# A change to a kernel

A Trainium2 kernel in Tile. Each change is traced through the code before it is run; then its result is given, and at the end why.

## The inputs

From the reference program:

~~~python
D_MODEL = 2048
BATCH = 1
SEQ = 256
DEPTH = 1
DEC_BATCH = 8
DEC_SEQ = 1
PAST_LEN = 2048
PAGE_SIZE = 128
D_MIX = D_MODEL
D_A = D_MIX // 2
D_B = D_MIX - D_A
H_A = 4
DK = D_A // H_A
DV = D_A // H_A
G_B = 8
CONV_W = 3
D_FF = 5504
CHUNK = 64
GATE_CAP = 15.0
EPS = 1e-6
D_IN_TOT = 4 * D_A + 2 * H_A + 3 * D_B
kernel_name = "hymba_mlstm_shortconv_macaron_step"
_drawn_inputs = setup_inputs
def setup_inputs(seed: int = 0) -> dict:
    key = jax.random.key(seed)
    ks = iter(jax.random.split(key, 32))
    f32 = jnp.float32
    def nrm(shape, scale):
        return jax.random.normal(next(ks), shape, f32) * scale
    def gain(shape):
        return 1.0 + nrm(shape, 0.05)
    b_in = jax.random.normal(next(ks), (DEPTH, H_A), f32) * 0.1
    b_fg = 3.0 + jax.random.normal(next(ks), (DEPTH, H_A), f32) * 0.1
    return {
        "x_prompt": nrm((BATCH, SEQ, D_MODEL), 1.0),
        "x_sample": nrm((DEC_BATCH, DEC_SEQ, D_MODEL), 1.0),
        "state_mlstm_C": nrm((DEPTH, DEC_BATCH, H_A, DK, DV), 0.1),
        "state_mlstm_n": nrm((DEPTH, DEC_BATCH, H_A, DK), 0.1),
        "state_mlstm_m": nrm((DEPTH, DEC_BATCH, H_A), 1.0),
        "state_conv": nrm((DEPTH, DEC_BATCH, CONV_W - 1, D_B), 1.0),
        "norm_ffn1": gain((DEPTH, D_MODEL)),
        "ffn1_gate": nrm((DEPTH, D_MODEL, D_FF), D_MODEL ** -0.5),
        "ffn1_up": nrm((DEPTH, D_MODEL, D_FF), D_MODEL ** -0.5),
        "ffn1_down": nrm((DEPTH, D_FF, D_MODEL), D_FF ** -0.5),
        "norm_mix": gain((DEPTH, D_MODEL)),
        "w_in": nrm((DEPTH, D_MODEL, D_IN_TOT), D_MODEL ** -0.5),
        "b_gates": jnp.concatenate([b_in, b_fg], axis=-1),
        "conv_w": nrm((DEPTH, CONV_W, D_B), CONV_W ** -0.5),
        "conv_b": nrm((DEPTH, D_B), 0.02),
        "norm_mlstm": gain((DEPTH, D_A)),
        "norm_conv": gain((DEPTH, D_B)),
        "w_out": nrm((DEPTH, D_MIX, D_MODEL), D_MIX ** -0.5),
        "norm_ffn2": gain((DEPTH, D_MODEL)),
        "ffn2_gate": nrm((DEPTH, D_MODEL, D_FF), D_MODEL ** -0.5),
        "ffn2_up": nrm((DEPTH, D_MODEL, D_FF), D_MODEL ** -0.5),
        "ffn2_down": nrm((DEPTH, D_FF, D_MODEL), D_FF ** -0.5),
        "norm_final": gain((D_MODEL,)),
    }
def setup_inputs(seed=0):
    import zlib
    import numpy as np
    out = dict(_drawn_inputs(seed))
    spreads = {}
    factors = {'conv_b': 4.82, 'norm_mlstm': 3.775, 'norm_ffn2': 3.65}
    for name, (base, spread) in spreads.items():
        noise = np.random.default_rng([zlib.crc32(name.encode()), seed]).standard_normal(out[name].shape)
        drawn = base * np.exp(spread * noise) if base else spread * noise
        out[name] = __import__('jax').numpy.asarray(drawn.astype(out[name].dtype))
    for name, factor in factors.items():
        out[name] = (out[name] * factor).astype(out[name].dtype)
    return out
~~~

## The kernel

This version passes the check below. Parts that the changes do not touch are left out, as marked.

~~~python
from contextlib import ExitStack
import concourse.bass as bass
import concourse.tile as tile
from concourse import mybir
from concourse.masks import make_identity
from concourse._compat import with_exitstack
F32 = mybir.dt.float32
F32R = mybir.dt.float32r
AF = mybir.ActivationFunctionType
ALU = mybir.AluOpType
D = 2048
KB = D // 128
SEQ = 256
NS = 8
T = SEQ + NS
DFF = 5504
NFB = DFF // 128
HALVES = (range(0, 22), range(22, NFB))
DA = 1024
NH = 4
HD = 256
EPS = 1e-6
CAP = 15.0
RS = {n: (2.0 * n) ** (-1.0 / 3.0) for n in (D, HD, 128)}
WK = 8
AHEAD = 3
WARM = 8
FIRST = [(0, 1), (1, 1)] + [(k, 2) for k in range(2, KB, 2)]
V_N1, V_MIX, V_N2, V_FIN = 0, 16, 32, 48
V_ML, V_NC, V_CB, V_CW = 64, 72, 80, 88
NV = 112
Q, K, V, O, GB, GC, XC = (8 * i for i in range(7))
def head_blocks(hd):
    return [p + 2 * hd + i for p in (Q, K, V) for i in range(2)]
def conv_blocks(cb):
    return [GC + cb, XC + cb, GB + cb]
MIX_ORDER = "h0 c0 c1 h1 c2 c3 h2 c4 c5 h3 c6 c7 o0 o1 o2 o3 o4 o5 o6 o7".split()
def mix_blocks(item):
    n = int(item[1])
    return {"h": head_blocks, "c": conv_blocks, "o": lambda ob: [O + ob]}[item[0]](n)
def weight_plan(a):
    plan = []
    def add(key, src, n, m=128):
        parts = -(-n // WK)
        cut = [n * i // parts for i in range(parts + 1)]
        for k0, k1 in zip(cut, cut[1:]):
            plan.append((key, src[:, k0:k1, :], k1 - k0, m, False))
    def ffn(layer, first):
        gu, d = a[f"w{layer}gu"], a[f"w{layer}d"]
        for half, blocks in enumerate(HALVES):
            for j in blocks:
                if j >= first:
                    add((layer, "g", j), gu[j, 0], KB)
                    add((layer, "u", j), gu[j, 1], KB)
            for db in range(KB):
                b0, b1 = blocks[0], blocks[-1] + 1
                add((layer, "d", half, db), d[db][:, b0:b1, :], b1 - b0)
    four = a["w1gu"][0:2].rearrange("j g p k m -> p (j g) k m")
    for k0, n in FIRST:
        plan.append(("four", four[:, :, k0 : k0 + n, :], 4 * n, 128, True))
    ffn("1", 2)
    add("gates", a["wg"], KB, 64)
    for item in MIX_ORDER:
        for b in mix_blocks(item):
            add(("in", b), a["win"][b], KB)
    for db in range(KB):
        add(("out", db), a["wout"][db], KB)
    ffn("2", 0)
    return plan
@with_exitstack
def hymba_step(ctx: ExitStack, tc: tile.TileContext, a: dict):
    nc = tc.nc
    PSUM = bass.MemoryType.PSUM
    const = ctx.enter_context(tc.tile_pool(name="const", bufs=1))
    hpool = ctx.enter_context(tc.tile_pool(name="hpool", bufs=1))
    xpool = ctx.enter_context(tc.tile_pool(name="xpool", bufs=1))
    wpool = ctx.enter_context(tc.tile_pool(name="wpool", bufs=3))
    tmp = ctx.enter_context(tc.tile_pool(name="tmp", bufs=2))
    psum = ctx.enter_context(tc.tile_pool(name="psum", bufs=4, space=PSUM))
    vecs = const.tile([128, NV], F32, name="vecs")
    h = []
    hpair = []
    for kb in range(0, KB, 2):
        t = hpool.tile([128, 2, T], F32, name=f"h{kb}", tag=f"h{kb}")
        hpair.append(t)
        h += [t[:, 0, :], t[:, 1, :]]
    bg = const.tile([64, 1], F32, name="bg")
    nc.gpsimd.dma_start(bg, a["bg"])
    ctx.enter_context(tc.manual_schedule())
    nc.scalar.dma_start(h[0], a["xt"][:, 0, :])
    nc.scalar.dma_start(vecs, a["vecs"])
    ones = const.tile([128, 128], F32, name="ones")
    nc.vector.memset(ones, 1.0)
    warm = const.tile([128, 1], F32, name="warm")
    nc.vector.memset(warm, 0.0)
    nc.scalar.copy(warm, warm)
    for _ in range(WARM):
        idle = psum.tile([128, 512], F32, tag="ps", name="idle", bufs=8)
        nc.tensor.matmul(idle[:, :128], ones, ones, start=True, stop=True)
    zeros = const.tile([128, SEQ], F32, name="zeros")
    nc.vector.memset(zeros, 0.0)
    eps = {}
    for n, s in RS.items():
        eps[n] = const.tile([128, 1], F32, name=f"eps{n}")
        nc.vector.memset(eps[n], EPS / (s * s))
    ident = const.tile([128, 128], F32, name="ident")
    make_identity(nc, ident)
    plan = weight_plan(a)
    ready = []
    def fetch():
        if not plan:
            return
        key, src, n, m, four = plan.pop(0)
        raw = wpool.tile([128, WK, 128], F32, tag="wraw", name="wraw", bufs=4)[:, :n, :m]
        dst = raw.rearrange("p (f k) m -> p f k m", f=4) if four else raw
        nc.sync.dma_start(dst, src)
        hi = wpool.tile([128, WK, 128], F32R, tag="whi", name="whi", bufs=AHEAD + 1)
        nc.scalar.copy(hi[:, :n, :m], raw)
        lo = wpool.tile([128, WK, 128], F32R, tag="wlo", name="wlo", bufs=AHEAD + 1)
        nc.vector.tensor_tensor(
            lo[:, :n, :m], raw, hi[:, :n, :m].bitcast(F32), op=ALU.subtract
        )
        ready.append((key, hi, lo, n))
    seq, agenda = [0], {}
    def at(delta, fn, *args):
        agenda.setdefault(int(seq[0]) + delta, []).append((fn, args))
    def tick(step=None):
        if step is None:
            seq[0] = int(seq[0]) + 1
        else:
            seq[0] += step
        for fn, args in agenda.pop(seq[0], []):
            fn(*args)
    def bank():
        return psum.tile([128, 512], F32, tag="ps", name="ps", bufs=8)
    def three(ps, wh, wl, xk, first, last):
        nc.tensor.matmul(ps, wh, xk[:, 0, :], start=first, stop=False)
        nc.tensor.matmul(ps, wh, xk[:, 1, :], start=False, stop=False)
        nc.tensor.matmul(ps, wl, xk[:, 0, :], start=False, stop=last)
    def product(key, x, order, m=128):
        tick()
        ps = bank()[:m, :T]
        k, half = 0, 0.5
        while k < len(order):
            while plan and len(ready) < AHEAD:
                fetch()
            got, hi, lo, n = ready.pop(0)
            assert got == key, (got, key)
            for i in range(n):
                three(
                    ps, hi[:, i, :m], lo[:, i, :m], x[order[k]], k == 0, k == len(order) - 1
                )
                k += 1
            fetch()
            tick(half)
            half = 0
        return ps
    def products4(x, ahead):
        ps = [bank()[:, :T] for _ in range(4)]
        ahead(FIRST[0])
        fetch()
        for g, (k0, n) in enumerate(FIRST):
            if g + 1 < len(FIRST):
                ahead(FIRST[g + 1])
                fetch()
            else:
                while len(ready) < AHEAD + 1:
                    fetch()
            _, hi, lo, _ = ready.pop(0)
            for k in range(n):
                for j in range(4):
                    three(
                        ps[j], hi[:, n * j + k, :], lo[:, n * j + k, :], x[k0 + k],
                        k0 + k == 0, k0 + k == KB - 1,
                    )
        return ps
    def t264(tag, bufs=2, p=128):
        return tmp.tile([p, T], F32, tag=tag, name=tag, bufs=bufs)
    def split(dst, src, gain=None):
        if gain is None:
            nc.scalar.copy(dst[:, 0, :], src)
            nc.vector.tensor_tensor(
                dst[:, 1, :], src, dst[:, 0, :].bitcast(F32), op=ALU.subtract
            )
        else:
            nc.scalar.activation(dst[:, 0, :], src, AF.Copy, scale=gain)
            nc.vector.scalar_tensor_tensor(
                dst[:, 1, :], src, gain, dst[:, 0, :].bitcast(F32),
                op0=ALU.mult, op1=ALU.subtract,
            )
    def rsqrt(out, ssum, n, later=False):
        s = RS[n]
        y = t264("rs_y", 1)
        w = ssum.shape[-1]
        nc.scalar.activation(
            y[:, :w], ssum, AF.Abs_reciprocal_sqrt, bias=eps[n], scale=1.0 / (n * s * s)
        )
        def newton():
            q = t264("rs_q", 1)
            nc.vector.scalar_tensor_tensor(
                q[:, :w], y[:, :w], -1.0, y[:, :w], op0=ALU.mult, op1=ALU.mult
            )
            nc.vector.scalar_tensor_tensor(
                q[:, :w], ssum, n * EPS, q[:, :w], op0=ALU.add, op1=ALU.mult
            )
            nc.vector.scalar_tensor_tensor(
                out, q[:, :w], 3.0 * n * s * s, y[:, :w], op0=ALU.add, op1=ALU.mult
            )
        if later:
            return newton
        newton()
    def column_sums(*src):
        ps = bank()[:, : src[0].shape[-1]]
        for i, s in enumerate(src):
            nc.tensor.matmul(ps, ones, s, start=(i == 0), stop=(i == len(src) - 1))
        return ps
    class Norm:
        def __init__(self, tag, col):
            self.tag, self.col, self.x, self.acc = tag, col, [None] * KB, None
        def block(self, kb, by_act=False):
            self.cut(kb)
            self.square(kb, by_act)
        def cut(self, kb):
            x = xpool.tile([128, 2, T], F32R, tag=f"x{kb}", name=f"x{self.tag}{kb}")
            split(x, h[kb], vecs[:, self.col + kb : self.col + kb + 1])
            self.x[kb] = x
            return x
        def square(self, kb, by_act=False):
            new = self.acc is None
            sq = t264("acc", 1) if new else t264("sq")
            if by_act:
                nc.scalar.activation(sq, h[kb], AF.Square)
            else:
                nc.gpsimd.tensor_tensor(sq, h[kb], h[kb], op=ALU.mult)
            if new:
                self.acc = sq
            else:
                nc.gpsimd.tensor_tensor(self.acc, self.acc, sq, op=ALU.add)
        def finish(self, *rest):
            self.r = t264("rstd", 1)
            rsqrt(self.r, column_sums(self.acc, *rest), D)
    def ffn(layer, norm, done, start=None):
        with tc.tile_pool(name=f"act_{norm.tag}", bufs=1) as apool:
            first = True
            for half, blocks in enumerate(HALVES):
                act = {}
                for i, j in enumerate(blocks):
                    if start is not None and j < 2:
                        if j == 0:
                            ps4 = start()
                        pg, pu = ps4[2 * j : 2 * j + 2]
                    else:
                        pg = product((layer, "g", j), norm.x, range(KB))
                        pu = None
                    if first:
                        norm.finish()
                        first = False
                    zg = t264("ta")
                    nc.vector.tensor_tensor(zg, pg, norm.r, op=ALU.mult)
                    sg = t264("tb")
                    nc.scalar.activation(sg, zg, AF.Silu)
                    if pu is None:
                        pu = product((layer, "u", j), norm.x, range(KB))
                    zu = t264("tc")
                    nc.vector.tensor_tensor(zu, pu, norm.r, op=ALU.mult)
                    nc.vector.tensor_tensor(zu, zu, sg, op=ALU.mult)
                    t = apool.tile([128, 2, T], F32R, tag=f"a{i}", name=f"a{i}")
                    split(t, zu)
                    act[j] = t
                for db in range(KB):
                    ps = product((layer, "d", half, db), act, list(blocks))
                    nc.vector.scalar_tensor_tensor(
                        h[db], ps, 0.5, h[db], op0=ALU.mult, op1=ALU.add
                    )
                    if half == 1:
                        done(db)
    n1 = Norm("1", V_N1)
    def ahead(part):
        k0, n = part
        if k0:
            nc.sync.dma_start(
                hpair[k0 // 2][:, k0 % 2 : k0 % 2 + n, :], a["xt"][:, k0 : k0 + n, :]
            )
        for kb in range(k0, k0 + n):
            n1.block(kb, kb % 2 == 0)
    nm = Norm("m", V_MIX)
    ffn("1", n1, nm.block, lambda: products4(n1.x, ahead))
    n2 = Norm("2", V_N2)
    mix(tc, a, nm, n2, h, dict(
        const=const, tmp=tmp, psum=psum, ident=ident, ones=ones, zeros=zeros, vecs=vecs, bg=bg,
        product=product, split=split, rsqrt=rsqrt, column_sums=column_sums, t264=t264,
        bank=bank, at=at, tick=tick,
    ))
    nf = Norm("f", V_FIN)
    def done(kb):
        gain = vecs[:, V_FIN + kb : V_FIN + kb + 1]
        if kb < KB - 1:
            nf.square(kb)
            nc.scalar.activation(h[kb], h[kb], AF.Copy, scale=gain)
        else:
            sq = t264("sq")
            nc.vector.tensor_tensor(sq, h[kb], h[kb], op=ALU.mult)
            nf.finish(sq)
            nc.scalar.activation(h[kb], h[kb], AF.Copy, scale=gain)
    ffn("2", n2, done)
    for kb in range(KB):
        nc.vector.tensor_tensor(h[kb], h[kb], nf.r, op=ALU.mult)
        if kb < 2:
            nc.sync.dma_start(a["yt"][:, kb, :], h[kb])
        elif kb % 2:
            nc.sync.dma_start(a["yt"][:, kb - 1 : kb + 1, :], hpair[kb // 2])
def mix(tc, a, nm, n2, h, e):
    nc = tc.nc
    const, tmp, psum, vecs, zeros, ones = (
        e["const"], e["tmp"], e["psum"], e["vecs"], e["zeros"], e["ones"])
    ident, bg = e["ident"], e["bg"]
    product, split, rsqrt, column_sums, t264 = (
        e["product"], e["split"], e["rsqrt"], e["column_sums"], e["t264"])
    bank, at, tick = e["bank"], e["at"], e["tick"]
    all_k = range(KB)
    def project(b, out=None, tag="ta"):
        ps = product(("in", b), nm.x, all_k)
        z = out if out is not None else t264(tag)
        nc.vector.tensor_tensor(z, ps, nm.r, op=ALU.mult)
        return z
    outer = ExitStack()
    keep = outer.enter_context(tc.tile_pool(name="keep", bufs=1))
    x3 = [None] * 16
    for cb in range(8):
        x3[8 + cb] = keep.tile([128, 2, T], F32R, tag=f"yb{cb}", name=f"yb{cb}")
    ha = [keep.tile([128, 2, T], F32, tag=f"ha{i}", name=f"ha{i}") for i in range(NH)]
    inner = ExitStack()
    mp = inner.enter_context(tc.tile_pool(name="mixp", bufs=1))
    psg = product("gates", nm.x, all_k, m=64)
    nm.finish()
    zg = t264("ta", p=64)
    nc.vector.tensor_tensor(zg, psg, nm.r[:64], op=ALU.mult)
    bg15 = const.tile([64, 1], F32, name="bg15")
    nc.vector.tensor_scalar_mul(bg15, bg, 1.0 / CAP)
    gl = mp.tile([64, T], F32, name="gl")
    la, lb, lc = (t264(tag, p=64) for tag in ("tb", "tc", "yc"))
    f = slice(32, 64)
    rows = mp.tile([8, 2 * HD + 2], F32, tag="r", name="rows")
    rows = rows[:4, : 2 * SEQ].rearrange("p (j t) -> p j t", j=2)
    drows = tc.dram_tile([4, 2, SEQ], F32, name="drows")
    icol = mp.tile([128, 2, 4], F32, name="icol")
    sm = mp.tile([8, 6, 4], F32, name="sm")
    mi, ms, si, wi, em, rd = (sm[:, i, :] for i in range(6))
    m0 = mp.tile([8, 4], F32, name="m0")
    nc.gpsimd.dma_start(m0, a["m0"])
    buf = mp.tile([128, 8, NS, 2], F32, name="buf")
    nc.gpsimd.dma_start(buf, a["conv0"])
    cvp = mp.tile([128, 8, 2], F32, name="cvp")
    cvs = mp.tile([128, 8, NS, 2], F32, name="cvs")
    def gates_cap():
        nc.scalar.activation(zg, zg, AF.Tanh, bias=bg15, scale=1.0 / CAP)
        nc.vector.tensor_scalar_mul(gl, zg, CAP)
        nc.scalar.activation(la[f], gl[f], AF.Abs)
        nc.scalar.activation(la[f], la[f], AF.Exp, scale=-1.0)
    def gates_log():
        nc.vector.tensor_scalar_add(lb[f], la[f], 2.0)
        nc.vector.reciprocal(lb[f], lb[f])
        nc.vector.tensor_tensor(la[f], la[f], lb[f], op=ALU.mult)
        nc.vector.tensor_tensor(lb[f], la[f], la[f], op=ALU.mult)
        nc.vector.tensor_scalar_mul(lc[f], lb[f], 1.0 / 15.0)
    def gates_series():
        for n in (13, 11, 9, 7, 5, 3):
            nc.vector.scalar_tensor_tensor(
                lc[f], lc[f], 1.0 / n, lb[f], op0=ALU.add, op1=ALU.mult
            )
    def gates_rows():
        nc.vector.scalar_tensor_tensor(lc[f], lc[f], 1.0, la[f], op0=ALU.add, op1=ALU.mult)
        nc.vector.tensor_scalar_min(lb[f], gl[f], 0.0)
        nc.vector.scalar_tensor_tensor(gl[f], lc[f], -2.0, lb[f], op0=ALU.mult, op1=ALU.add)
        nc.vector.tensor_copy(rows[:, 0, :], gl[32:36, :SEQ])
        nc.vector.tensor_tensor_scan(
            rows[:, 1, :], rows[:, 0, :], gl[0:4, :SEQ], 0.0, op0=ALU.add, op1=ALU.max
        )
        nc.gpsimd.dma_start(drows, rows)
        nc.gpsimd.dma_start(a["m_p"], rows[:, 1, SEQ - 1 : SEQ])
    def gates_by_token():
        pst = bank()
        for sb in range(2):
            nc.tensor.transpose(
                pst[:, 64 * sb : 64 * sb + 64], gl[:, 128 * sb : 128 * sb + 128], ident[:64, :64]
            )
# ... lines 387 to 390 left out
        gs = mp.tile([8, 64], F32, name="gs")
# ... lines 392 to 397 left out
        nc.scalar.activation(em, ms, AF.Exp, scale=-1.0)
# ... lines 399 to 401 left out
    class Head:
        def __init__(self, hd):
            self.hd = hd
            self.n = mp.tile([8, HD], F32, tag="n", name="n")
# ... lines 406 to 412 left out
            for n, b in enumerate(head_blocks(hd)):
                t = mp.tile([128, T], F32, tag=f"qkv{n}", name="qkv", bufs=2)
# ... lines 415 to 437 left out
        def load_decays(self):
            self.bc = mp.tile([128, 2, SEQ], F32, tag="bc", name="bc", bufs=1)
            nc.gpsimd.dma_start(self.bc, drows[self.hd].partition_broadcast(128))
        def mask_log_f(self):
            self.ex = []
            for sb in range(2):
                w = SEQ - 128 * sb
                x = mp.tile([128, w], F32, tag=f"ex{sb}", name="ex", bufs=2)
                nc.gpsimd.affine_select(
                    x, self.bc[:, 0, 128 * sb :], pattern=[[1, w]], compare_op=ALU.is_gt,
                    fill=0.0, base=0, channel_multiplier=-1,
                )
                self.ex.append(x)
        def decays(self):
            for sb, x in enumerate(self.ex):
                w = SEQ - 128 * sb
                nc.vector.tensor_tensor_scan(
                    x, x, zeros[:, :w], icol[:, sb, self.hd : self.hd + 1],
                    op0=ALU.add, op1=ALU.add,
                )
                nc.vector.tensor_tensor(x, x, self.bc[:, 1, 128 * sb :], op=ALU.subtract)
        def decays_exp(self):
            for x in self.ex:
                nc.scalar.activation(x, x, AF.Exp)
            self.emb = mp.tile([128, SEQ], F32, tag="emb", name="emb", bufs=2)
            nc.scalar.activation(self.emb, self.bc[:, 1, :], AF.Exp, scale=-1.0)
        def mask_decays(self):
            for sb, x in enumerate(self.ex):
                nc.gpsimd.affine_select(
                    x, x, pattern=[[1, SEQ - 128 * sb]], compare_op=ALU.is_ge,
                    fill=0.0, base=0, channel_multiplier=-1,
                )
        def scores(self):
            self.ps = ps = bank()
            for sb in range(2):
                w = SEQ - 128 * sb
                for i in range(2):
                    nc.tensor.matmul(
                        ps[:, 256 * sb : 256 * sb + w],
                        self.k[i][:, 128 * sb : 128 * sb + 128], self.q[i][:, 128 * sb : SEQ],
                        start=(i == 0), stop=(i == 1),
                    )
        def weigh(self):
            self.p = []
            for sb in range(2):
                w = SEQ - 128 * sb
                t = mp.tile([128, w], F32, tag=f"p{sb}", name="p")
                nc.vector.scalar_tensor_tensor(
                    t, self.ps[:, 256 * sb : 256 * sb + w], 1.0 / 16.0, self.ex[sb],
                    op0=ALU.mult, op1=ALU.mult,
                )
                self.p.append(t)
        def by_token(self):
            self.pk, self.pv = pk, pv = bank(), bank()
            for sb in range(2):
                for i in range(2):
                    c = slice(256 * sb + 128 * i, 256 * sb + 128 * i + 128)
                    s = slice(128 * sb, 128 * sb + 128)
                    nc.tensor.transpose(pk[:, c], self.k[i][:, s], ident)
                    nc.tensor.transpose(pv[:, c], self.v[i][:, s], ident)
        def keys_values(self):
            pk, pv = self.pk, self.pv
            self.vt = vt = mp.tile([128, 2, HD + 1], F32, tag="vt", name="vt")
            nc.gpsimd.memset(vt[:, :, HD : HD + 1], 1.0)
            self.kt = kt = mp.tile([128, 2, HD], F32, tag="kt", name="kt")
            for sb in range(2):
                w = SEQ - 128 * sb
                nc.vector.tensor_scalar(
                    kt[:, sb, :], pk[:, 256 * sb : 256 * sb + 256],
                    self.ex[sb][:, w - 1 : w], 1.0 / 16.0, op0=ALU.mult, op1=ALU.mult,
                )
            nc.scalar.copy(vt[:, :, :HD], pv.rearrange("p (s c) -> p s c", s=2))
# ... lines 510 to 522 left out
        def size(self):
            self.den = mp.tile([128, SEQ], F32, tag="den", name="den")
            nc.scalar.activation(self.den, self.pd[:, :SEQ], AF.Abs)
        def invert(self):
            nc.vector.tensor_tensor(self.den, self.den, self.emb, op=ALU.max)
            nc.vector.reciprocal(self.den, self.den)
        def divide(self):
            for eb in range(2):
                nc.vector.tensor_tensor(
                    ha[self.hd][:, eb, :SEQ], self.pn[:, 256 * eb : 256 * eb + 256], self.den,
                    op=ALU.mult,
                )
        def state(self):
            self.pc = []
            for db in range(2):
                pc = bank()
                self.pc.append(pc)
                for sb in range(2):
                    nc.tensor.matmul(
                        pc[:, : HD + 1], self.kt[:, sb, 128 * db : 128 * db + 128],
                        self.vt[:, sb, :], start=(sb == 0), stop=(sb == 1),
                    )
        def keep_state(self):
            co = mp.tile([128, 2, HD + 1], F32, tag="co", name="co")
            for db, pc in enumerate(self.pc):
                nc.scalar.copy(co[:, db, :], pc[:, : HD + 1])
            nc.gpsimd.dma_start(a["c_p"][:, self.hd], co)
        def samples(self):
            self.pq = pq = bank()
            for i in range(2):
                nc.tensor.transpose(
                    pq[:8, 128 * i : 128 * i + 128], self.q[i][:, SEQ:T], ident
                )
                nc.tensor.transpose(
                    pq[:8, 256 + 128 * i : 384 + 128 * i], self.k[i][:, SEQ:T], ident
                )
        def sample_vectors(self):
            hd, pq = self.hd, self.pq
            self.vs = vs = mp.tile([128, 2, NS], F32, tag="vs", name="vs", bufs=2)
            for i in range(2):
                nc.gpsimd.tensor_copy(vs[:, i, :], self.v[i][:, SEQ:T])
            r = mp.tile([8, 2 * HD + 2], F32, tag="r", name="r")
# ... lines 565 to 573 left out
            junk = mp.tile([128, HD], F32, tag="jk", name="jk")[:8]
# ... lines 575 to 586 left out
        def sample_state(self, n):
            c = mp.tile([128, 2, 2, HD], F32, tag="cs", name="cs", bufs=3)
            nc.gpsimd.dma_start(
                c, a["c0"][2 * n : 2 * n + 2, self.hd].rearrange("b p e d -> p b e d")
            )
            self.c.append(c)
        def sample_rows(self, n):
            rb = mp.tile([128, 2, 2 * HD + 2], F32, tag="rb", name="rb", bufs=3)
            nc.gpsimd.dma_start(rb, self.dr[2 * n : 2 * n + 2].partition_broadcast(128))
            self.rb.append(rb)
        def sample_update(self, n):
            rb, c = self.rb[n], self.c[n]
            for b in range(2):
                wk = rb[:, b, HD : 2 * HD]
                vk = mp.tile([128, HD], F32, tag="vk", name="vk", bufs=2)
# ... lines 602 to 605 left out
                nc.scalar.activation(
                    c[:, b], c[:, b], AF.Copy, scale=rb[:, b, 2 * HD : 2 * HD + 1]
                )
                for eb, add in enumerate((vk, wk)):
                    nc.gpsimd.tensor_tensor(c[:, b, eb], c[:, b, eb], add, op=ALU.add)
        def sample_output(self, n):
            rb, c = self.rb[n], self.c[n]
            nc.gpsimd.dma_start(
                a["c_s"][2 * n : 2 * n + 2, self.hd].rearrange("b p e d -> p b e d"), c
            )
            num = mp.tile([128, 2, 2], F32, tag="num", name="num", bufs=2)
            jk = mp.tile([128, HD], F32, tag="jk", name="jk", bufs=1)
# ... lines 618 to 623 left out
            for eb in range(2):
                nc.vector.tensor_tensor(
                    ha[self.hd][:, eb, SEQ + 2 * n : SEQ + 2 * n + 2], num[:, eb, :],
                    rb[:, :, 2 * HD + 1], op=ALU.mult,
                )
        def squares(self):
            x = ha[self.hd]
            self.sq, sq1 = t264("rs"), t264("rs_q", 1)
            for i, t in enumerate((self.sq, sq1)):
                nc.gpsimd.tensor_tensor(t, x[:, i, :], x[:, i, :], op=ALU.mult)
            nc.gpsimd.tensor_tensor(self.sq, self.sq, sq1, op=ALU.add)
        def norm(self):
            self.rs = t264("rs")
            self.newton = rsqrt(self.rs, column_sums(self.sq), HD, later=True)
        def scale(self):
            self.newton()
            x, rs = ha[self.hd], self.rs
            for i in range(2):
                nc.vector.tensor_tensor(x[:, i, :], x[:, i, :], rs, op=ALU.mult)
    class Conv:
        def __init__(self, cb):
            self.cb = cb
            self.zc = project(GC + cb, tag="ta")
            self.zx = project(XC + cb, tag="tb")
            at(1, self.inputs)
            at(1.5, self.first_tap)
            at(2, self.other_taps)
            at(3, self.gated)
            at(3.5, self.square)
            at(4, self.sums)
            at(4.5, self.scale)
            at(5, self.high)
            at(5.5, self.low)
            self.zb = project(GB + cb, tag="tc")
        def inputs(self):
            cb, zc, zx = self.cb, self.zc, self.zx
            self.u = u = mp.tile([128, SEQ + 2 + 3 * NS], F32, tag="u", name="u", bufs=2)
            us = u[:, SEQ + 2 :].rearrange("p (b j) -> p b j", j=3)
            nc.gpsimd.memset(u[:, 0:2], 0.0)
            nc.vector.tensor_tensor(u[:, 2 : SEQ + 2], zc[:, :SEQ], zx[:, :SEQ], op=ALU.mult)
            nc.gpsimd.tensor_copy(us[:, :, 0:2], buf[:, cb])
            nc.vector.tensor_tensor(us[:, :, 2], zc[:, SEQ:], zx[:, SEQ:], op=ALU.mult)
            nc.gpsimd.tensor_copy(cvp[:, cb, :], u[:, SEQ : SEQ + 2])
            nc.gpsimd.tensor_copy(cvs[:, cb], us[:, :, 1:3])
            self.y = y = t264("yc")
            self.taps = (
                (y[:, :SEQ], lambda j: u[:, j : j + SEQ]),
                (y[:, SEQ:], lambda j: us[:, :, j]),
            )
        def col(self, j):
            return vecs[:, V_CW + 8 * j + self.cb : V_CW + 8 * j + self.cb + 1]
        def first_tap(self):
            bias = vecs[:, V_CB + self.cb : V_CB + self.cb + 1]
            for dst, tap in self.taps:
                nc.scalar.activation(dst, tap(0), AF.Identity, bias=bias, scale=self.col(0))
        def other_taps(self):
            for dst, tap in self.taps:
                for j in (1, 2):
                    nc.vector.scalar_tensor_tensor(
                        dst, tap(j), self.col(j), dst, op0=ALU.mult, op1=ALU.add
                    )
        def gated(self):
            y = self.y
            nc.vector.tensor_tensor(y, y, self.zb, op=ALU.mult)
        def square(self):
            self.sq = t264("sq")
            nc.scalar.activation(self.sq, self.y, AF.Square)
        def sums(self):
            self.rs = t264("rs")
            self.newton = rsqrt(self.rs, column_sums(self.sq), 128, later=True)
        def scale(self):
            self.newton()
            col = vecs[:, V_NC + self.cb : V_NC + self.cb + 1]
            nc.vector.scalar_tensor_tensor(
                self.y, self.y, col, self.rs, op0=ALU.mult, op1=ALU.mult
            )
        def high(self):
            nc.scalar.copy(x3[8 + self.cb][:, 0, :], self.y)
        def low(self):
            t = x3[8 + self.cb]
            nc.vector.tensor_tensor(
                t[:, 1, :], self.y, t[:, 0, :].bitcast(F32), op=ALU.subtract
            )
    def gate(ob):
        zo = project(O + ob, tag="ta")
        so = t264("tb")
        nc.scalar.activation(so, zo, AF.Sigmoid)
        t = ha[ob // 2][:, ob % 2, :]
        nc.vector.scalar_tensor_tensor(
            t, t, vecs[:, V_ML + ob : V_ML + ob + 1], so, op0=ALU.mult, op1=ALU.mult
        )
    last = len(MIX_ORDER) - 2
    for item in MIX_ORDER[:last]:
        {"h": Head, "c": Conv, "o": gate}[item[0]](int(item[1]))
    nc.gpsimd.dma_start(a["conv_p"], cvp)
    nc.gpsimd.dma_start(a["conv_s"], cvs)
    inner.close()
    with tc.tile_pool(name="x3a", bufs=1, reuse_waits="tile") as x3p:
        def cut(ob):
            x3[ob] = x3p.tile([128, 2, T], F32R, tag=f"xa{ob}", name=f"xa{ob}")
            split(x3[ob], ha[ob // 2][:, ob % 2, :])
        tail = [int(item[1]) for item in MIX_ORDER[last:]]
        for ob in range(8):
            if ob not in tail:
                at(1 + 0.5 * (ob // 2), cut, ob)
        for ob in tail:
            gate(ob)
            cut(ob)
        order = list(range(8, 16)) + list(range(8))
        for db in range(KB):
            ps = product(("out", db), x3, order)
            nc.vector.tensor_tensor(h[db], h[db], ps, op=ALU.add)
            n2.block(db)
    outer.close()
def _f(x):
    import numpy as np
    return np.ascontiguousarray(x)
def _blocks(w, cols=128):
    k, n = w.shape
    return _f(w.reshape(k // 128, 128, n // cols, cols).transpose(2, 1, 0, 3))
def _cols(v):
    return v.reshape(-1, 128).T
def kernel(**inputs):
    import numpy as np
    import concourse.bacc as bacc
    from concourse.bass_utils import run_bass_kernel_spmd
    i = {k: np.asarray(v) for k, v in inputs.items()}
    arrays = {}
    x = np.concatenate([i["x_prompt"].reshape(SEQ, D), i["x_sample"].reshape(NS, D)], 0)
    arrays["xt"] = _f(x.T.reshape(KB, 128, T).transpose(1, 0, 2))
    for n in "12":
        g, u = _blocks(i[f"ffn{n}_gate"][0]), _blocks(i[f"ffn{n}_up"][0])
# ... lines 756 to 762 left out
    arrays["win"] = _blocks(np.concatenate([w[:, :g0], w[:, c0:]], 1))
    order = list(range(8, 16)) + list(range(8))
    wo = i["w_out"][0].reshape(KB, 128, D)[order].reshape(D, D)
    arrays["wout"] = _blocks(wo)
    bg = np.zeros((64, 1), w.dtype)
    bg[0:4, 0], bg[32:36, 0] = i["b_gates"][0, :4], i["b_gates"][0, 4:]
    arrays["bg"] = bg
    arrays["vecs"] = _f(np.concatenate(
        [_cols(i["norm_ffn1"][0]), _cols(i["norm_mix"][0]), _cols(i["norm_ffn2"][0]),
         _cols(i["norm_final"]), _cols(i["norm_mlstm"][0]), _cols(i["norm_conv"][0]),
# ... lines 773 to 778 left out
    outs = {
        "yt": (128, KB, T), "c_p": (128, NH, 2, HD + 1), "m_p": (NH, 1), "conv_p": (128, 8, 2),
        "c_s": (NS, NH, 128, 2, HD), "n_s": (NS, NH, HD), "m_s": (NS, NH),
        "conv_s": (128, 8, NS, 2),
# ... lines 783 to 785 left out
    for name, arr in arrays.items():
        feed[f"in_{name}"] = arr
        aps[name] = nc.dram_tensor(f"in_{name}", arr.shape, F32, kind="ExternalInput").ap()
    for name, shape in outs.items():
        aps[name] = nc.dram_tensor(f"out_{name}", shape, F32, kind="ExternalOutput").ap()
# ... lines 791 to 810 left out
~~~

## The check

Each version is built for the chip and then run in the instruction-level simulator with its race detector on. The run must end, and the outputs must be finite and agree with the reference within bounds. A version can fail by a data race, a semaphore race, a deadlock, NaN or inf, wrong values, a read of memory that it has not written, or a refusal by the build. The simulator fills memory that was never written with NaN and refuses most reads of bytes that still belong to an earlier tile. Tile gives a tile its slot at its first write; tiles of one tag take their slots in the order in which the code first writes them, while other ready work may be reordered; a deadlock over slots is found when the kernel is built.

## Change 1, to the kernel above

~~~diff
--- before.py
+++ after.py
@@ -6,6 +6,7 @@
 from concourse._compat import with_exitstack
 F32 = mybir.dt.float32
 F32R = mybir.dt.float32r
+F16 = mybir.dt.float16
 AF = mybir.ActivationFunctionType
 ALU = mybir.AluOpType
 D = 2048
@@ -21,10 +22,14 @@
 HD = 256
 EPS = 1e-6
 CAP = 15.0
-RS = {n: (2.0 * n) ** (-1.0 / 3.0) for n in (D, HD, 128)}
 WK = 8
-AHEAD = 3
 WARM = 8
+SW, SX, S3 = 2.0**14, 2.0**8, 2.0**8
+SA = {"1": 2.0**9, "2": 2.0**7}
+SEEN = 16
+SUMS = (2.0**20, 2.0**60)
+SQUARES = (2.0, 2.0**29)
+NSTAT = 320
 FIRST = [(0, 1), (1, 1)] + [(k, 2) for k in range(2, KB, 2)]
 V_N1, V_MIX, V_N2, V_FIN = 0, 16, 32, 48
 V_ML, V_NC, V_CB, V_CW = 64, 72, 80, 88
@@ -67,10 +72,22 @@
         add(("out", db), a["wout"][db], KB)
     ffn("2", 0)
     return plan
+def hymba_step(tc: tile.TileContext, a: dict):
+    with tc.tile_pool(name="verdict", bufs=1) as pool:
+        bad = pool.tile([1, 1], mybir.dt.int32, name="bad")
+        step(tc, a, bad)
+        again = tc.nc.values_load(bad, min_val=0, max_val=1)
+    with tc.If(again > 0):
+        step(tc, a)
 @with_exitstack
-def hymba_step(ctx: ExitStack, tc: tile.TileContext, a: dict):
+def step(ctx: ExitStack, tc: tile.TileContext, a: dict, bad=None):
     nc = tc.nc
     PSUM = bass.MemoryType.PSUM
+    half_size = bad is not None
+    PART = F16 if half_size else F32R
+    sw, sx, s3 = (SW, SX, S3) if half_size else (1.0, 1.0, 1.0)
+    sa = SA if half_size else {"1": 1.0, "2": 1.0}
+    AHEAD = 5 if half_size else 3
     const = ctx.enter_context(tc.tile_pool(name="const", bufs=1))
     hpool = ctx.enter_context(tc.tile_pool(name="hpool", bufs=1))
     xpool = ctx.enter_context(tc.tile_pool(name="xpool", bufs=1))
@@ -99,27 +116,43 @@
         nc.tensor.matmul(idle[:, :128], ones, ones, start=True, stop=True)
     zeros = const.tile([128, SEQ], F32, name="zeros")
     nc.vector.memset(zeros, 0.0)
-    eps = {}
-    for n, s in RS.items():
-        eps[n] = const.tile([128, 1], F32, name=f"eps{n}")
-        nc.vector.memset(eps[n], EPS / (s * s))
+    rs, eps = {}, {}
+    for n, g in ((D, 1.0 / (sw * sx)), (D, 1.0), (HD, 1.0), (128, 1.0)):
+        rs[n, g] = s = (g / (2.0 * n)) ** (1.0 / 3.0)
+        eps[n, g] = const.tile([128, 1], F32, name=f"eps{n}_{g}")
+        nc.vector.memset(eps[n, g], EPS / (s * s))
+    gains = vecs
+    if half_size:
+        gains = const.tile([128, V_FIN], F32, name="gains")
+        nc.vector.tensor_scalar_mul(gains, vecs[:, :V_FIN], sx)
     ident = const.tile([128, 128], F32, name="ident")
     make_identity(nc, ident)
     plan = weight_plan(a)
     ready = []
+    def high(dst, src, scale=1.0):
+        if half_size or not isinstance(scale, float):
+            nc.scalar.activation(dst, src, AF.Copy, scale=scale)
+        else:
+            nc.scalar.copy(dst, src)
+    def low(dst, src, hi, scale=1.0):
+        hi = hi if half_size else hi.bitcast(F32)
+        if half_size or not isinstance(scale, float):
+            nc.vector.scalar_tensor_tensor(
+                dst, src, scale, hi, op0=ALU.mult, op1=ALU.subtract
+            )
+        else:
+            nc.vector.tensor_tensor(dst, src, hi, op=ALU.subtract)
     def fetch():
         if not plan:
             return
         key, src, n, m, four = plan.pop(0)
-        raw = wpool.tile([128, WK, 128], F32, tag="wraw", name="wraw", bufs=4)[:, :n, :m]
+        raw = wpool.tile([128, WK, 128], F32, tag="wraw", name="wraw", bufs=AHEAD + 1)[:, :n, :m]
         dst = raw.rearrange("p (f k) m -> p f k m", f=4) if four else raw
         nc.sync.dma_start(dst, src)
-        hi = wpool.tile([128, WK, 128], F32R, tag="whi", name="whi", bufs=AHEAD + 1)
-        nc.scalar.copy(hi[:, :n, :m], raw)
-        lo = wpool.tile([128, WK, 128], F32R, tag="wlo", name="wlo", bufs=AHEAD + 1)
-        nc.vector.tensor_tensor(
-            lo[:, :n, :m], raw, hi[:, :n, :m].bitcast(F32), op=ALU.subtract
-        )
+        hi = wpool.tile([128, WK, 128], PART, tag="whi", name="whi", bufs=AHEAD + 1)
+        high(hi[:, :n, :m], raw, sw)
+        lo = wpool.tile([128, WK, 128], PART, tag="wlo", name="wlo", bufs=AHEAD + 1)
+        low(lo[:, :n, :m], raw, hi[:, :n, :m], sw)
         ready.append((key, hi, lo, n))
     seq, agenda = [0], {}
     def at(delta, fn, *args):
@@ -176,24 +209,59 @@
         return ps
     def t264(tag, bufs=2, p=128):
         return tmp.tile([p, T], F32, tag=tag, name=tag, bufs=bufs)
-    def split(dst, src, gain=None):
-        if gain is None:
-            nc.scalar.copy(dst[:, 0, :], src)
-            nc.vector.tensor_tensor(
-                dst[:, 1, :], src, dst[:, 0, :].bitcast(F32), op=ALU.subtract
-            )
-        else:
-            nc.scalar.activation(dst[:, 0, :], src, AF.Copy, scale=gain)
-            nc.vector.scalar_tensor_tensor(
-                dst[:, 1, :], src, gain, dst[:, 0, :].bitcast(F32),
-                op0=ALU.mult, op1=ALU.subtract,
-            )
-    def rsqrt(out, ssum, n, later=False):
-        s = RS[n]
+    def split(dst, src, scale):
+        high(dst[:, 0, :], src, scale)
+        low(dst[:, 1, :], src, dst[:, 0, :], scale)
+    stat = squares = None
+    stats, norms, verdicts = [], [], []
+    if half_size:
+        stat = const.tile([128, NSTAT], F32, name="stat")
+        nc.gpsimd.memset(stat, 2.0 * SUMS[0])
+        squares = const.tile([128, 8], F32, name="squares")
+    def watch(ps, rows=None):
+        if half_size:
+            j = len(stats)
+            stats.append(j)
+            for r in rows or [slice(0, 128)]:
+                nc.vector.tensor_reduce(
+                    stat[r, j : j + 1], ps[r, T - SEEN : T], axis=mybir.AxisListType.X,
+                    op=ALU.add, apply_absolute_value=True,
+                )
+    def watch_norm(ssum):
+        if half_size:
+            j = 2 * len(norms)
+            norms.append(j)
+            for i, op in enumerate((ALU.min, ALU.add)):
+                nc.vector.tensor_reduce(
+                    squares[:, j + i : j + i + 1], ssum, axis=mybir.AxisListType.X, op=op
+                )
+    def judge(x, bounds, turn=None):
+        n = x.shape[-1]
+        ok = tmp.tile([128, NSTAT], F32, tag="ok", name="ok", bufs=1)[:, :n]
+        nc.vector.tensor_scalar(ok, x, bounds[0], None, op0=ALU.is_ge)
+        nc.vector.scalar_tensor_tensor(
+            ok, x, bounds[1], ok, op0=ALU.is_le, op1=ALU.mult
+        )
+        if turn is not None:
+            nc.vector.tensor_scalar(
+                ok[:, turn], ok[:, turn], -1.0, 1.0, op0=ALU.mult, op1=ALU.add
+            )
+        all_ok = const.tile([128, 1], F32, name=f"verdict{len(verdicts)}")
+        nc.vector.tensor_reduce(all_ok, ok, axis=mybir.AxisListType.X, op=ALU.min)
+        verdicts.append(all_ok)
+    def try_overflow():
+        parts = const.tile([128, 2, SEEN], F16, name="over")
+        split(parts, ones[:, :SEEN], 1e9)
+        nc.vector.tensor_reduce(
+            stat[:, 0:2], parts, axis=mybir.AxisListType.X, op=ALU.add,
+            apply_absolute_value=True,
+        )
+    def rsqrt(out, ssum, n, g=1.0, later=False):
+        s = rs[n, g]
         y = t264("rs_y", 1)
         w = ssum.shape[-1]
         nc.scalar.activation(
-            y[:, :w], ssum, AF.Abs_reciprocal_sqrt, bias=eps[n], scale=1.0 / (n * s * s)
+            y[:, :w], ssum, AF.Abs_reciprocal_sqrt, bias=eps[n, g], scale=1.0 / (n * s * s)
         )
         def newton():
             q = t264("rs_q", 1)
@@ -221,8 +289,8 @@
             self.cut(kb)
             self.square(kb, by_act)
         def cut(self, kb):
-            x = xpool.tile([128, 2, T], F32R, tag=f"x{kb}", name=f"x{self.tag}{kb}")
-            split(x, h[kb], vecs[:, self.col + kb : self.col + kb + 1])
+            x = xpool.tile([128, 2, T], PART, tag=f"x{kb}", name=f"x{self.tag}{kb}")
+            split(x, h[kb], gains[:, self.col + kb : self.col + kb + 1])
             self.x[kb] = x
             return x
         def square(self, kb, by_act=False):
@@ -236,9 +304,12 @@
                 self.acc = sq
             else:
                 nc.gpsimd.tensor_tensor(self.acc, self.acc, sq, op=ALU.add)
-        def finish(self, *rest):
+        def finish(self, *rest, last=False):
             self.r = t264("rstd", 1)
-            rsqrt(self.r, column_sums(self.acc, *rest), D)
+            self.ssum = column_sums(self.acc, *rest)
+            rsqrt(self.r, self.ssum, D, 1.0 if last else 1.0 / (sw * sx))
+            if not last:
+                at(2, watch_norm, self.ssum)
     def ffn(layer, norm, done, start=None):
         with tc.tile_pool(name=f"act_{norm.tag}", bufs=1) as apool:
             first = True
@@ -257,6 +328,7 @@
                         first = False
                     zg = t264("ta")
                     nc.vector.tensor_tensor(zg, pg, norm.r, op=ALU.mult)
+                    watch(pg)
                     sg = t264("tb")
                     nc.scalar.activation(sg, zg, AF.Silu)
                     if pu is None:
@@ -264,17 +336,22 @@
                     zu = t264("tc")
                     nc.vector.tensor_tensor(zu, pu, norm.r, op=ALU.mult)
                     nc.vector.tensor_tensor(zu, zu, sg, op=ALU.mult)
-                    t = apool.tile([128, 2, T], F32R, tag=f"a{i}", name=f"a{i}")
-                    split(t, zu)
+                    t = apool.tile([128, 2, T], PART, tag=f"a{i}", name=f"a{i}")
+                    split(t, zu, sa[layer])
+                    watch(pu)
                     act[j] = t
                 for db in range(KB):
                     ps = product((layer, "d", half, db), act, list(blocks))
                     nc.vector.scalar_tensor_tensor(
-                        h[db], ps, 0.5, h[db], op0=ALU.mult, op1=ALU.add
+                        h[db], ps, 0.5 / (sw * sa[layer]), h[db], op0=ALU.mult, op1=ALU.add
                     )
                     if half == 1:
                         done(db)
+                    watch(ps)
     n1 = Norm("1", V_N1)
+    if half_size:
+        stats += [0, 1]
+        at(8, try_overflow)
     def ahead(part):
         k0, n = part
         if k0:
@@ -289,7 +366,8 @@
     mix(tc, a, nm, n2, h, dict(
         const=const, tmp=tmp, psum=psum, ident=ident, ones=ones, zeros=zeros, vecs=vecs, bg=bg,
         product=product, split=split, rsqrt=rsqrt, column_sums=column_sums, t264=t264,
-        bank=bank, at=at, tick=tick,
+        bank=bank, at=at, tick=tick, watch=watch, high=high, low=low, PART=PART, s3=s3,
+        out_scale=1.0 / (sw * s3),
     ))
     nf = Norm("f", V_FIN)
     def done(kb):
@@ -300,8 +378,14 @@
         else:
             sq = t264("sq")
             nc.vector.tensor_tensor(sq, h[kb], h[kb], op=ALU.mult)
-            nf.finish(sq)
+            nf.finish(sq, last=True)
             nc.scalar.activation(h[kb], h[kb], AF.Copy, scale=gain)
+    early = []
+    def judge_early():
+        early.append(len(stats))
+        judge(stat[:, : early[0]], SUMS, slice(0, 2))
+    if half_size:
+        at(2 * NFB + 2 * KB - 8, judge_early)
     ffn("2", n2, done)
     for kb in range(KB):
         nc.vector.tensor_tensor(h[kb], h[kb], nf.r, op=ALU.mult)
@@ -309,6 +393,18 @@
             nc.sync.dma_start(a["yt"][:, kb, :], h[kb])
         elif kb % 2:
             nc.sync.dma_start(a["yt"][:, kb - 1 : kb + 1, :], hpair[kb // 2])
+    if half_size:
+        watch_norm(nf.ssum)
+        judge(stat[:, early[0] : len(stats)], SUMS)
+        judge(squares, SQUARES)
+        ps = bank()[:1, :1]
+        for i, v in enumerate(verdicts):
+            nc.tensor.matmul(
+                ps, v, ones[:, :1], start=(i == 0), stop=(i == len(verdicts) - 1)
+            )
+        some = const.tile([1, 1], F32, name="some")
+        nc.vector.tensor_scalar(some, ps, 128.0 * len(verdicts) - 0.5, None, op0=ALU.is_lt)
+        nc.vector.tensor_copy(bad, some)
 def mix(tc, a, nm, n2, h, e):
     nc = tc.nc
     const, tmp, psum, vecs, zeros, ones = (
@@ -317,17 +413,19 @@
     product, split, rsqrt, column_sums, t264 = (
         e["product"], e["split"], e["rsqrt"], e["column_sums"], e["t264"])
     bank, at, tick = e["bank"], e["at"], e["tick"]
+    watch, high, low, PART = e["watch"], e["high"], e["low"], e["PART"]
     all_k = range(KB)
     def project(b, out=None, tag="ta"):
         ps = product(("in", b), nm.x, all_k)
         z = out if out is not None else t264(tag)
         nc.vector.tensor_tensor(z, ps, nm.r, op=ALU.mult)
+        watch(ps)
         return z
     outer = ExitStack()
     keep = outer.enter_context(tc.tile_pool(name="keep", bufs=1))
     x3 = [None] * 16
     for cb in range(8):
-        x3[8 + cb] = keep.tile([128, 2, T], F32R, tag=f"yb{cb}", name=f"yb{cb}")
+        x3[8 + cb] = keep.tile([128, 2, T], PART, tag=f"yb{cb}", name=f"yb{cb}")
     ha = [keep.tile([128, 2, T], F32, tag=f"ha{i}", name=f"ha{i}") for i in range(NH)]
     inner = ExitStack()
     mp = inner.enter_context(tc.tile_pool(name="mixp", bufs=1))
@@ -335,6 +433,7 @@
     nm.finish()
     zg = t264("ta", p=64)
     nc.vector.tensor_tensor(zg, psg, nm.r[:64], op=ALU.mult)
+    watch(psg, [slice(0, 4), slice(32, 36)])
     bg15 = const.tile([64, 1], F32, name="bg15")
     nc.vector.tensor_scalar_mul(bg15, bg, 1.0 / CAP)
     gl = mp.tile([64, T], F32, name="gl")
@@ -650,10 +749,10 @@
             at(2, self.other_taps)
             at(3, self.gated)
             at(3.5, self.square)
-            at(4, self.sums)
-            at(4.5, self.scale)
-            at(5, self.high)
-            at(5.5, self.low)
+            at(4.5, self.sums)
+            at(5, self.scale)
+            at(5.5, self.high)
+            at(6, self.low)
             self.zb = project(GB + cb, tag="tc")
         def inputs(self):
             cb, zc, zx = self.cb, self.zc, self.zx
@@ -698,12 +797,10 @@
                 self.y, self.y, col, self.rs, op0=ALU.mult, op1=ALU.mult
             )
         def high(self):
-            nc.scalar.copy(x3[8 + self.cb][:, 0, :], self.y)
+            high(x3[8 + self.cb][:, 0, :], self.y, e["s3"])
         def low(self):
             t = x3[8 + self.cb]
-            nc.vector.tensor_tensor(
-                t[:, 1, :], self.y, t[:, 0, :].bitcast(F32), op=ALU.subtract
-            )
+            low(t[:, 1, :], self.y, t[:, 0, :], e["s3"])
     def gate(ob):
         zo = project(O + ob, tag="ta")
         so = t264("tb")
@@ -720,8 +817,8 @@
     inner.close()
     with tc.tile_pool(name="x3a", bufs=1, reuse_waits="tile") as x3p:
         def cut(ob):
-            x3[ob] = x3p.tile([128, 2, T], F32R, tag=f"xa{ob}", name=f"xa{ob}")
-            split(x3[ob], ha[ob // 2][:, ob % 2, :])
+            x3[ob] = x3p.tile([128, 2, T], PART, tag=f"xa{ob}", name=f"xa{ob}")
+            split(x3[ob], ha[ob // 2][:, ob % 2, :], e["s3"])
         tail = [int(item[1]) for item in MIX_ORDER[last:]]
         for ob in range(8):
             if ob not in tail:
@@ -732,8 +829,11 @@
         order = list(range(8, 16)) + list(range(8))
         for db in range(KB):
             ps = product(("out", db), x3, order)
-            nc.vector.tensor_tensor(h[db], h[db], ps, op=ALU.add)
+            nc.vector.scalar_tensor_tensor(
+                h[db], ps, e["out_scale"], h[db], op0=ALU.mult, op1=ALU.add
+            )
             n2.block(db)
+            watch(ps)
     outer.close()
 def _f(x):
     import numpy as np
~~~

### Trace

1. Hunks in order.
- `F16` added.
- `RS` and `AHEAD` removed; scales `SW, SX, S3, SA`, bounds and `NSTAT = 320` added.
- `hymba_step` runs `step` with `bad` [1,1] int32, loads it, and reruns `step` under `tc.If`.
- `rs`/`eps` keyed by (n, g); `gains` [128,48]; `high`/`low`; `wraw/whi/wlo` have AHEAD+1 = 6 slots.
- `split` is scaled; `stat`, `squares`, `watch`, `watch_norm`, `judge` (tag `ok`), `try_overflow` added; `rsqrt` takes g.
- `Norm.cut` writes fp16; `finish` keeps the PSUM `ssum` and defers `watch_norm` by 2.
- `ffn`: fp16 `act`, watches, rescaled down product, `at(8, try_overflow)`.
- `judge_early`, final judges, verdict matmul.
- `mix`: fp16 `x3`, watches, Conv stages moved 0.5 later, `out_scale`.

2. Agenda clock. `product` calls `tick()`, which gives int+1, then `tick(0.5)` after part one and `tick(0)` afterwards. `at` keys on `int(seq[0]) + delta`.
- In ffn1, `products4` does not tick, so `finish` sets key 2 and `try_overflow` key 8.
- ffn2 has 86 + 32 = 118 products. `judge_early` at +110 fires at the start of product 110, so `early[0]` exists for the final judge.
- Conv: in `__init__` int = s. Product s+1 is its own GB, and s+2 to s+4 belong to the next item. For c0, c1's stages sit at s+4 onwards.

3. Do the shifted Conv stages break a ring? Take c0 at s and c1 at s+3.
- `yc` (2 slots): c0 holds it from s+1.5 to s+6, c1 from s+4.5 to s+9. The next conv's `inputs` comes after a head's six products, at s+13 or later.
- `sq`: c0 writes at s+3.5 and reads at s+4.5. c1 writes at s+6.5.
- `rs_y` (1 slot): c0 writes at s+4.5 and `newton` reads at s+5. c1 writes at s+7.5.
- c7 finishes 6 ticks after its XC, inside o0 to o5 and before `inner.close()`.
- c1's `sums` and `scale` (s+7.5, s+8) fall inside the next head's projections. `Head.norm` also writes `rs_y` and defers its reader. The Head schedule (lines 406 to 437) is left out, so a second write between s+7.5 and s+8 cannot be placed. The printed change moves `sums` and `scale` together and keeps the half-tick window the same length.

4. Can a deferred `watch_norm` block the 8-slot `ps` ring?
- n1: ps4 takes four banks, `ssum` is the fifth, product 1 takes the sixth. `tick()` of product 2 emits the read before its `bank()`.
- nm and n2: the read is emitted two products later, after one product bank plus any staged ones. An eighth allocation is not reached in the printed lines.
- nf: `ssum` is read at the end, before the verdict `bank()`.
- All four norms write `squares` columns 0 to 7 on 128 partitions before `judge(squares, ...)` reads them.

5. `stat` column count: 2 + ffn1 (86 + 32 = 118) + gates 1 + projections (24 + 24 + 8 = 56) + out 16 + ffn2 118 = 311, which is under 320. The memset covers all of it, including the gate rows not reduced (2^21, inside SUMS). The partition slices 0:4 and 32:36 have matching starts on input and output, and each reduce has one PSUM input.

6. Scale algebra. With y ≈ s·(ssum/n + EPS)^(-1/2) and A = ssum + n·EPS, y² = s²n/A. So out = (3ns² − ns²)·y = 2n·s³·rstd = g·rstd for s³ = g/2n.
- Gate and up products carry sw·sx, removed by g = 2^-22.
- Down products are divided by sw·sa, and out by sw·s3.
- The final norm uses g = 1.
- In the fallback the keys (D,1.0) coincide, since 1.0/(1.0·1.0) = 1.0, and the lookup still resolves.
- `gains` covers columns 0 to 47, which holds V_N1, V_MIX and V_N2. `nf` never cuts.
- The activation argument is mean/s² with s² = 2^(-68/3) ≈ 1.5e-7, so about 7e6. The Trainium skill does not say anything about this function's range. The Newton step squares any small relative error.

7. fp16 range, limit 65504.
- Weights: about 0.022·5.5·2^14 ≈ 2000.
- x: norm1 gives 5·1.1·256. For n2, |h| up to about 10, times 3.65·1.1·256, is about 10^4.
- ffn1 act: limit 128, with products of unit normals near 20.
- ffn2 act: limit 512. g and u have σ 3.65, so the product is 13.3·|z1·z2|, and over 1.45M values the maximum is near 13·13 ≈ 175.
- x3: limit 256. Head outputs are about 4·3.8·1.1, and conv outputs are normalised.
- None of these overflows. hi + lo carries about 22 bits, and only the lo·lo term is dropped.

8. `try_overflow` splits `ones` with scale 1e9 into fp16. The conversion overflows by design: hi is inf, lo = 1e9 − inf = −inf, and the absolute sums are inf. No NaN arises, because the reduce adds magnitudes.
- In `judge`, `is_ge` gives 1, `is_le` gives 0, and `turn` flips columns 0:2 to 1.
- If the conversion saturates instead, the sum is 16·65504 = 1,048,064, which is below 2^20 = 1,048,576. `is_ge` gives 0 and the flip again gives 1.
- These values reach only `stat`, never an output. The check asks for finite outputs. Whether an intermediate inf stops the run is not stated, and this remains the open risk.

9. Verdict value.
- Watched sums: gate products are about 16·0.8·2^22, down products about 16·0.5·2^23, out products about 16·2^22. All lie inside [2^20, 2^60].
- Squares: the minimum is about 2048, and the sum is about 264·2048·(a few), under 2^29.
- The matmul `v` [128,1] × `ones[:, :1]` accumulates 3·128 = 384 with `start` on the first only. 384 < 383.5 is false, so `bad` = 0 and the If body is skipped.
- If a bound did fail, the fallback is the earlier arithmetic with scales 1.0. `ctx` closes the first step's pools on return.

10. Space per partition, first pass.
- Weights: `wraw` 6·4096 + `whi`/`wlo` 12·2048 = 49,152 bytes, the same as 12·4096 before.
- x, act and x3 tiles halve.
- Additions are `stat` and `ok` at 1,280 bytes each plus small tiles.
- The fallback matches the old layout.
- Weight ring depth: `ready` holds 5, one is popped and in use, and `fetch()` follows its matmuls. `products4` fills to 6, counting the last `four` part. That fits 6 slots.

11. Operand legality. fp16×fp16 matmuls write fp32 PSUM. fp16 writes go to SBUF only. GpSimd touches only SBUF `stat`. `ok` has one slot, and each judge's min-reduce precedes the next judge's write on VectorE.

12. Weighing. No printed line gives a certain fault. The possible ones, in the order they would be met:
- a builder refusal around `values_load`, `tc.If` or a second `manual_schedule`;
- an `rs_y` clash with the unseen Head schedule;
- the deliberate inf in `over`.

The riskiest new access is the reduce of `parts` into `stat[:, 0:2]`. It is closed by the `turn` flip `ok[:, turn] * -1 + 1`, which keeps the inf out of every output. The forecast is a pass.

Verdict before the run: it passes the check (chance of passing: 66 in 100).

### Result

The version produced NaN or inf.

~~~text
NonfiniteError: over_1022 has 2048 nonfinite elements, 100%
~~~

## Trying a fix

Step 8 left this risk open: `over_1022` is `parts`, and 2048 = 128·`SEEN` is one half, all nonfinite because 1e9 overflows `F16`. The probe needs finite sums outside `SUMS`: `F32` parts scaled by `SUMS[1]` give 2^64 and 0, one beyond each bound.

~~~diff
--- before.py
+++ after.py
@@ -251,6 +251,6 @@
         verdicts.append(all_ok)
     def try_overflow():
-        parts = const.tile([128, 2, SEEN], F16, name="over")
-        split(parts, ones[:, :SEEN], 1e9)
+        parts = const.tile([128, 2, SEEN], F32, name="over")
+        split(parts, ones[:, :SEEN], SUMS[1])
         nc.vector.tensor_reduce(
             stat[:, 0:2], parts, axis=mybir.AxisListType.X, op=ALU.add,
~~~

Each high element is 2^60 and each low element 0, so nothing stored is infinite. `judge` fails 2^64 by the upper bound and 0 by the lower; `turn` flips both to 1. The tile grows from 64 to 128 bytes per partition. The probe no longer performs an fp16 conversion overflow, but still tests `judge`. A later race or an unexpected true verdict, hidden until now, is the remaining risk. Chance of passing: 82 in 100.

The patched version passed the check.

The pass confirms that the overflow was what stopped the run, and that the finite probe is accepted; the patched version was not run on a chip. The patch cures the fault: no inf is formed. It gives up the fp16 conversion overflow that `try_overflow` was to exercise, since its parts are now `F32`, but both bounds of `judge` and the `turn` flip are exercised. No other constant scale that the printed code applies to an `F16` tile exceeds that dtype's limit.

## Why change 1 failed

The deciding rule comes from the message: the simulator stops when an instruction such as `low` reads a nonfinite element from an on-chip tile, even one whose values reach no output. Before the change no such probe existed, and the parts were `F32R` tiles with no constant scale such as 1e9.

By the code, only the checker objects. `over` feeds only `stat[:, 0:2]`, and from there `bad`, which selects between keeping the first pass and rerunning in fp32r. This was not run on a chip.

The trace in hindsight. Step 8 foresaw the inf but reasoned: "These values reach only `stat`, never an output." It left an intermediate inf as "the open risk", and the forecast discounted that risk, although the check lists NaN or inf as a failure on its own.

Step 12 is false in calling the access "closed by the `turn` flip". The flip acts on `ok`, long after `over` has been written, and cannot make `over` finite. The overflow does not depend on the inputs or the schedule, so "No printed line gives a certain fault" was wrong too.

The other suspicions, the build around `tc.If` and the `rs_y` clash, concern lines that stand unchanged in the patched version, which passed the check.

To carry over. When a change adds narrow-dtype tiles or a self-test, compare each constant scale, times the values that it multiplies, with the limit of the dtype it is written to. A deliberate inf in an on-chip tile that a vector instruction then reads stops this check even if none of its values reaches an output.
